# A change to a kernel

A Trainium2 kernel in raw Bass. Each change is traced through the code before it is run; then its result is given, and at the end why.

## The inputs

From the reference program:

~~~python
D_MODEL = 1024
BATCH = 1
SEQ = 256
DEPTH = 2
EPS = 1e-6
BLOCK_Q = 128
D_FF = 2816
GLA_HEADS = 4
GLA_DK = 64
GLA_DV = 128
GLA_GATE_RANK = 16
GLA_GATE_NORMALIZER = 16.0
GLA_CHUNK = 64
FOX_HEADS = 8
FOX_DH = 64
DSA_HEADS = 16
DSA_DH = 64
DSA_LATENT = 256
IDX_HEADS = 8
IDX_DIM = 64
TOPK_MAX = 256
T5_BUCKETS = 32
T5_MAX_DIST = 128
N_EVEN = (DEPTH + 1) // 2
N_ODD = DEPTH // 2
EVEN_SIZES = (GLA_HEADS * GLA_DK, GLA_HEADS * GLA_DK, GLA_HEADS * GLA_DV, GLA_HEADS * GLA_DV, GLA_GATE_RANK,
              FOX_HEADS * FOX_DH, FOX_HEADS * FOX_DH, FOX_HEADS * FOX_DH, FOX_HEADS)
ODD_SIZES = (DSA_HEADS * DSA_DH, DSA_LATENT, IDX_HEADS * IDX_DIM, IDX_DIM, IDX_HEADS)
D_IN_EVEN = sum(EVEN_SIZES)
D_IN_ODD = sum(ODD_SIZES)
EVEN_SPLITS = tuple(int(v) for v in np.cumsum(EVEN_SIZES)[:-1])
ODD_SPLITS = tuple(int(v) for v in np.cumsum(ODD_SIZES)[:-1])
D_MIX_EVEN = GLA_HEADS * GLA_DV + FOX_HEADS * FOX_DH
D_MIX_ODD = DSA_HEADS * DSA_DH
N_HEADS = 8
def setup_inputs(seed=0):
    out = dict(first_inputs(seed))
    for name, value in second_inputs(seed + 1).items():
        if name != "x":
            out[name + "_2"] = value
    return out
def setup_inputs(seed=0):
    import zlib
    import numpy as np
    out = dict(_drawn_inputs(seed))
    spreads = {}
    factors = {'gla_b_gate': 5.069,
     'gla_norm_g': 3.243,
     'mla_kv_norm_g': 8.0,
     'final_norm_g': 2.691,
     'conv_dw_b_2': 7.91,
     'conv_ln_g_2': 26.032,
     'conv_ln_b_2': 24.769}
    for name, (base, spread) in spreads.items():
        noise = np.random.default_rng([zlib.crc32(name.encode()), seed]).standard_normal(out[name].shape)
        drawn = base * np.exp(spread * noise) if base else spread * noise
        out[name] = __import__('jax').numpy.asarray(drawn.astype(out[name].dtype))
    for name, factor in factors.items():
        out[name] = (out[name] * factor).astype(out[name].dtype)
    return out
~~~

## The kernel

This version passes the check below. Parts that the changes do not touch are left out, as marked.

~~~python
import math
from contextlib import ExitStack
import numpy as np
import concourse.bass as bass
from concourse import mybir
ALU = mybir.AluOpType
ACT = mybir.ActivationFunctionType
F32 = mybir.dt.float32
F32R = mybir.dt.float32r
I32 = mybir.dt.int32
P = 128
T = 256
TB = T // P
D = 1024
KT = D // P
# ... lines 16 to 31 left out
CT = CW // P
# ... lines 33 to 36 left out
BIAS_COLS = 384
# ... lines 38 to 43 left out
V_NORM, V_FINAL, V_GLA, V_MLA, V_MIXG, V_MIXB, V_FFNG, V_FFNB = 0, 48, 56, 57, 59, 75, 91, 107
# ... lines 45 to 67 left out
        self.sem, self.first, self.times, self.total = sem, {}, {}, 0
# ... lines 69 to 71 left out
    def at(self, stage, n=None):
        return self.first[stage] + (self.times[stage] if n is None else n)
def shifted(value, turn, per_turn):
    return value if turn is None else turn * per_turn + value
def build(nc, A, out, upto=None):
    ctx = ExitStack()
    def sb(name, shape, dt=F32):
        return ctx.enter_context(nc.sbuf_tensor(name, shape, dt))
    def signal(name):
        return Signal(ctx.enter_context(nc.semaphore(name)))
    STAGES = [("rms", "rms0"), ("ffn", "ffn0"), ("rms", "rms1"), ("even", "even"), ("rms", "rms2"), ("ffn", "ffn1"),
# ... lines 83 to 87 left out
    if upto is not None:
        STAGES = STAGES[:[s for _, s in STAGES].index(upto) + 1]
    KIND = {s: k for k, s in STAGES}
    CHUNKS_OF = {"ffn": 2 * FF_STEPS + 4 * len(DOWN["ffn"]), "sq": FF2_STEPS + 4 * len(DOWN["sq"]), "even": 16, "odd": 11, "mix": 26}
    base, n_chunks = {}, 0
    for kind, s in STAGES:
        base[s] = n_chunks
        n_chunks += CHUNKS_OF.get(kind, 0)
    raw = sb("raw", [P, RING, CHUNK])
    wh = sb("wh", [P, RING, CHUNK], F32R)
    wl = sb("wl", [P, RING, CHUNK], F32R)
    x = sb("x", [P, KT, T])
    xn = sb("xn", [P, KT, T])
# ... lines 101 to 106 stand in the diff
    vecT = sb("vecT", [P, 4, P])
    adaT = sb("adaT", [P, 2, 2, 48])
    fold = sb("fold", [P, 4, 2, KT])
    epsc = sb("epsc", [P, 2])
    early = sb("early", [P, 1])
    bias_rows = nc.dram_tensor("bias_rows", (16, BIAS_COLS), F32)
    nm = sb("nm", [P, 4, 2])
    rs = sb("rs", [P, 4, 2])
    ri = sb("ri", [P, 4, 2])
    cmask = sb("cmask", [P, 384])
    tri = sb("tri", [P, P])
    trib = sb("trib", [P, P], I32)
    wsm = sb("wsm", [P, KT, 136])
    bfox = sb("bfox", [P, 1])
# ... lines 121 to 126 left out
        def __init__(self, at=0):
# ... lines 128 to 147 left out
    glow = c.take(T)
    at_z = c.at
    zs, za, gk = c.take(2 * T), c.take(2 * T), c.take(2 * T)
    fz, fa, fsum = c.take(T), c.take(T), c.take(T)
# ... lines 152 to 169 left out
    kix, wix = c.take(T), c.take(T)
# ... lines 171 to 207 left out
    c = Carver(9 * 1024)
    bt = c.take(16 + 2 * BIAS_COLS)
    xin = c.take(TB * D, "p (b d) -> p b d", b=TB)
    rows = c.take(4 * P, "p (a d) -> p a d", a=4)
# ... lines 212 to 217 stand in the diff
    loaded = [signal(f"loaded{i}") for i in range(RING)]
    hi_made = signal("hi_made")
    lo_made = signal("lo_made")
    chunk_used = signal("chunk_used")
# ... lines 222 to 224 left out
    const_made = signal("const_made")
    setup_pe = signal("setup_pe")
    vec_made = signal("vec_made")
    x_ready = signal("x_ready")
# ... lines 229 to 234 stand in the diff
    xl_made = signal("xl_made")
    right_out = signal("right_out")
    a_made = signal("a_made")
    b_made = signal("b_made")
# ... lines 239 to 247 left out
    gla_act = signal("gla_act")
    gla_dve = signal("gla_dve")
# ... lines 250 to 253 left out
    mla_act = signal("mla_act")
# ... lines 255 to 270 left out
    ada_summed = signal("ada_summed")
# ... lines 272 to 285 left out
    cen_made = signal("cen_made")
    ln_made = signal("ln_made")
# ... lines 288 to 290 left out
    stored = signal("stored")
    x_ready.plan("in", 4)
    x_of, xstage, heads_of = {}, "in", {}
# ... lines 294 to 300 stand in the diff
                xh_made.plan(s, KT)
                xl_made.plan(s, KT)
            else:
                x_ready.plan(s, KT)
                xstage = s
        if kind == "even":
# ... lines 307 to 309 left out
            x_ready.plan(s, 4)
# ... lines 311 to 319 left out
        if kind == "mod":
            for g in (xn_made, xh_made, xl_made):
                g.plan(s, KT)
        if kind == "mix":
# ... lines 324 to 326 left out
            conv_made.plan(s, CONV_K * 2)
            for g, n in ((rope_pe, 4), (rope_dve, 4), (ao_made, 4), (cln_pe, 2), (cln_act, 3 + CT), (cln_dve, 1 + CT),
                         (xh_made, 1 + 2 + 4), (xl_made, 1 + 2 + 4), (merged, 4), (y_out, 4), (x_ready, 4)):
# ... lines 330 to 336 stand in the diff
            y_out.plan(s, KT)
        if s in heads_of:
            for g in (score_made, ns_made, p_made, pn_made, pt_made, pt_out, pv_made):
# ... lines 340 to 351 left out
    def xr(stage, k):
        src = x_of[stage]
# ... lines 354 to 358 left out
    def vec(tile, row):
        return vecT[:, tile, row:row + 1]
# ... lines 361 to 369 left out
    M_ACT = {n: i + 1 for i, n in enumerate(["small", *(f"wuk{i}" for i in four), "widx",
# ... lines 371 to 435 left out
    def _(sp):
# ... lines 437 to 445 left out
        for name, pattern, row, tile in t0:
            src = A[name].rearrange(pattern, d=P)
            sp.dma_start(rows[row:row + src.shape[0], tile, :], src).then_inc(in_loaded.sem, 16)
        for l in range(2):
            src = A["conv_dw_w_2"][l].rearrange("j (k d) -> (j k) d", d=P)
# ... lines 451 to 461 left out
        def load(c, src, view, turn=None, per_turn=0):
# ... lines 463 to 525 left out
        def sp_odd(s):
            for n, col in enumerate(ODD_COLS):
# ... lines 528 to 531 left out
                if n == 4:
# ... lines 533 to 536 left out
                    src = bass.AP(bias_rows, 0, [[1, P], [BIAS_COLS, 16], [1, T]])
# ... lines 538 to 571 left out
    def _(pool):
# ... lines 573 to 592 left out
        for at in (0, 256):
# ... lines 594 to 635 left out
        def pool_rope():
# ... lines 637 to 639 left out
            for i in range(2):
# ... lines 641 to 644 left out
                src = ang
                for part in TWO_PI:
                    link(pool.tensor_scalar(part_turns, turns, part, None, ALU.mult))
                    link(pool.tensor_tensor(red, src, part_turns, ALU.subtract))
                    src = red
# ... lines 650 to 675 left out
    def _(pe):
# ... lines 677 to 683 left out
        def pe_setup():
            pe.wait_ge(const_made.sem, N_IDENT)
            pe.wait_ge(x_loaded.sem, 16 * TB)
# ... lines 687 to 699 left out
        def pe_table():
            pe.wait_ge(const_made.sem, N_CONST)
            pe.wait_ge(table_loaded.sem, 16 * 2)
            pe.wait_ge(root_made.sem, 1)
            pe.matmul(bank[0][0:16, 0:BIAS_COLS], bt[0:32, 0:16], bt[0:32, 16:16 + BIAS_COLS], start=True,
                      stop=True).then_inc(setup_pe.sem, 1)
        def pe_rms(s):
            pe_stats(s, range(6 if KIND.get(x_of[s]) == "ffn" else 0, KT))
        def pe_stats(s, tiles):
# ... lines 709 to 720 stand in the diff
            per = n_in * STEP_BODY
            def pair(o, k, hi_w, lo_w, halves, start, stop):
                pe.matmul(o[:, 0:T], lo_w, halves[:, 0, :], start=start, stop=False, skip_group_check=True)
                return pe.matmul(o.rearrange("p (h t) -> p h t", h=2), hi_w, halves, start=False, stop=stop, skip_group_check=True)
# ... lines 725 to 773 left out
        def pe_chunk(s, n, c, tokens_out):
# ... lines 775 to 777 left out
            for m in range(2):
                for k in range(KT):
                    o = bank[2 + n % 2][:, m * T:(m + 1) * T]
                    if tokens_out:
                        tok = slice(m * P, (m + 1) * P)
                        col = slice(k * T, (k + 1) * T)
# ... lines 784 to 900 left out
        def pe_even(s, moving):
            c0 = base[s]
            def small():
# ... lines 904 to 910 stand in the diff
                for b in range(TB):
                    o = bank[7][:, b * T:(b + 1) * T]
                    pe.matmul(o, glow[0:16, b * P:(b + 1) * P], wgate[0:16, :], start=True, stop=False)
                    last = pe.matmul(o, ones[0:1, :], bgate[0:1, :], start=False, stop=True)
                last.then_inc(gla_pe.sem, 1)
            def cumulate():
                pe.wait_ge(gla_dve.sem, G_DVE["gk"])
                for m in range(2):
                    for b in range(TB):
# ... lines 920 to 922 left out
            def turn_keys():
                pe.wait_ge(gla_dve.sem, G_DVE["decayed"])
# ... lines 925 to 928 left out
            def scores():
                pe.wait_ge(gla_act.sem, G_ACT["keT"])
# ... lines 931 to 936 left out
            def chunk_states():
                pe.wait_ge(gla_dve.sem, G_DVE["A"])
# ... lines 939 to 960 left out
            def norm():
                pe.wait_ge(gla_act.sem, G_ACT["osq"])
# ... lines 963 to 974 left out
            pe.wait_ge(gla_dve.sem, G_DVE["o"])
            pe.wait_ge(gla_dve.sem, G_DVE["fsum"])
            pe_pairs(s)
            pe_out(s, c0 + 12)
        def pe_odd(s, moving):
            c0 = base[s]
            def turn_wuk():
                pe.wait_ge(mla_loaded.sem, 16)
                for g in range(4):
                    for j in range(4):
                        m = 4 * (g % 2) + j
                        last = pe.transpose(bank[QUAD[g]][:, j * P:(j + 1) * P], wuk[:, m, (g // 2) * P:(g // 2 + 1) * P], ident[:, :])
# ... lines 987 to 993 stand in the diff
                last.then_inc(mla_pe.sem, 1)
            def cnorm():
                pe.wait_ge(mla_act.sem, M_ACT["csq"])
                for l in range(2):
                    last = pe.matmul(bank[7][:, 0:T], ones[:, :], csq[:, l * T:(l + 1) * T], start=(l == 0), stop=(l == 1))
                last.then_inc(mla_pe.sem, 1)
            def index():
                pe_ada("ffn2")
                pe.wait_ge(mla_act.sem, M_ACT["small"])
                for b in range(TB):
                    last = pe.transpose(bank[6][:, b * 8:(b + 1) * 8], wix[0:8, b * P:(b + 1) * P], ident[0:8, 0:8])
                last.then_inc(mla_pe.sem, 1)
                pe.wait_ge(proj_out.sem, proj_out.at(s, 2))
                for h in range(8):
                    pe.wait_ge(mla_act.sem, M_ACT[f"relu{h - 4}"] if h >= 4 else M_ACT["widx"])
                    b = bank[QUAD[h % 4]]
                    for o, qt, kt in ((b[:, 0:P], slice(0, P), slice(0, P)), (b[:, P:384], slice(P, T), slice(0, T))):
                        last = pe.matmul(o, in_slots(O_QI, h)[:, qt], kix[half(h), kt], start=True, stop=True)
                    last.then_inc(mla_pe.sem, 1)
            def keys():
                pe.wait_ge(mla_act.sem, M_ACT["relu7"])
# ... lines 1015 to 1022 left out
            def values():
                pe.wait_ge(wuv_loaded.sem, 16 * 2)
                for g in range(4):
                    pe.wait_ge(mla_act.sem, M_ACT[f"K{g}"])
# ... lines 1027 to 1048 left out
        def pe_mix(s, moving):
# ... lines 1050 to 1078 left out
            for n in range(4):
# ... lines 1080 to 1087 left out
                for m in range(4):
                    for k in range(4):
                        at = slice(k * 512 + m * P, k * 512 + (m + 1) * P)
                        kk = 4 * (n // 2) + k
                        last = three(bank[first + m // 2][:, (m % 2) * T:(m % 2 + 1) * T], wh[:, c % RING, at], wl[:, c % RING, at],
                                     xh[:, kk, :], xl[:, kk, :], start=(k == 0), stop=(k == 3))
                last.then_inc(chunk_used.sem, 1)
            pe_out(s, c0 + 22)
        def pe_ln(s):
# ... lines 1097 to 1104 stand in the diff
                    pe.wait_ge(x_ready.sem, x_ready.at(xstage, k + 1))
                    for b in range(TB):
                        last = pe.transpose(bank[2 * q + b][:, (k % 4) * P:(k % 4 + 1) * P], x[:, k, b * P:(b + 1) * P], ident[:, :])
                last.then_inc(out_made.sem, 1)
        pe_setup()
        moving = None
        for (_, before), (kind, s) in zip([(None, None)] + STAGES, STAGES):
            if kind == "rms":
                pe_rms(s)
                if before == "ffn1":
# ... lines 1115 to 1130 left out
    def _(act):
        def hi(c, turn=None, per_turn=0):
# ... lines 1133 to 1138 left out
            act.activation(wh[:, c % RING, at], raw[:, c % RING, at], ACT.Copy).then_inc(hi_made.sem, 1)
        def act_setup():
            for q in range(4):
                act.wait_ge(setup_pe.sem, q + 1)
                act.activation(x[:, 2 * q:2 * q + 2, :].rearrange("p k t -> p (k t)"), bank[q][:, :], ACT.Copy).then_inc(x_ready.sem, 1)
        def act_table():
            rows8 = bt[0:16, 16 + BIAS_COLS:16 + 2 * BIAS_COLS]
            act.wait_ge(setup_pe.sem, 6)
            act.activation(rows8, bank[0][0:16, 0:BIAS_COLS], ACT.Copy, scale=8.0).then_inc(act_step.sem, 1)
            act.wait_ge(act_step.sem, 1)
            act.dma_start(bias_rows.ap(), rows8).then_inc(bias_stored.sem, 16)
        def act_squares(s, tiles):
            for k in tiles:
                act.wait_ge(x_ready.sem, xr(s, k))
# ... lines 1153 to 1158 stand in the diff
            act_squares(s, range(6 if KIND.get(x_of[s]) == "ffn" else 0, KT))
# ... lines 1160 to 1167 stand in the diff
            for k in range(KT):
                act.wait_ge(xn_made.sem, xn_made.at(s, k + 1))
                act.activation(xh[:, k, :], xn[:, k, :], ACT.Copy).then_inc(xh_made.sem, 1)
            if s == "rms0":
# ... lines 1172 to 1174 left out
        def act_ffn(s):
# ... lines 1176 to 1178 left out
            def step(i, st, turn):
                c = c0 + n_in * st
                mine = slice(2 * i, 2 * i + 2) if turn is None else bass.ds(i * 2, 2)
                if n_in == 1:
                    act.wait_ge(chunk_used.sem, shifted(c + 1, turn, per))
                    first = 2 + 2 * (st % 3)
                    act.activation(qa, psum[:, first:first + 2, T:2 * T], ACT.Copy).then_inc(right_out.sem, 1)
                    hi(c + RING, turn, per)
                    act.wait_ge(h_made.sem, shifted(h_made.at(s, st + 1), turn, STEP_BODY))
                    act.activation(hx[:, mine, 0, :], qh, ACT.Copy).then_inc(hh_made.sem, 1)
# ... lines 1189 to 1192 left out
                act.activation(ra, psum[:, 4:6, T:2 * T], ACT.Copy).then_inc(right_out.sem, 1)
# ... lines 1194 to 1206 left out
            for g, j, c, _, _ in down_chunks(s):
                if KIND[s] == "sq" and j == len(DOWN["sq"]) - 1:
                    act.wait_ge(chunk_used.sem, c + 1)
                    for m in range(2):
# ... lines 1211 to 1213 left out
                        act.activation(qy[:, k % 4, :], bank[2 * (g % 2) + m][:, 0:T], ACT.Identity,
                                       scale=ada(int(s[2:]), 5, k, 1)).then_inc(y_out.sem, 1)
# ... lines 1216 to 1256 left out
        def act_pairs(s):
# ... lines 1258 to 1266 left out
            def evacuate(h):
                act.wait_ge(pt_made.sem, pt_made.at(s, h + 1))
                act.activation(pt[:, h % 4, :], bank[6 + h % 2][:, 0:384], ACT.Copy).then_inc(pt_out.sem, 1)
            def upper(p):
                act.wait_ge(pv_made.sem, pv_made.at(s, 2 * p + 2))
                act.activation(xh[:, X_TILE[s] + p, :], bank[p % 2][:, 0:T], ACT.Copy).then_inc(xh_made.sem, 1)
# ... lines 1273 to 1281 left out
        def act_even(s):
            c0 = base[s]
            act.wait_ge(bias_stored.sem, 16)
# ... lines 1285 to 1291 stand in the diff
            def log_sigmoid():
                act.wait_ge(gla_dve.sem, G_DVE["fabs"])
                link(act.activation(za, za, ACT.Exp, scale=-1.0))
                link(act.activation(fa[32:40, :], fa[32:40, :], ACT.Exp, scale=-1.0))
                act.activation(za, za, ACT.Ln, bias=1.0).then_inc(gla_act.sem, 1)
                act.activation(fa[32:40, :], fa[32:40, :], ACT.Ln, bias=1.0).then_inc(gla_act.sem, 1)
            def cumulated():
                act.wait_ge(gla_pe.sem, G_PE["G"])
                act.activation(gs.rearrange("p m t -> p (m t)"), bank[7][:, :], ACT.Copy).then_inc(gla_act.sem, 1)
            def decays():
                act.wait_ge(gla_act.sem, G_ACT["gs"])
# ... lines 1303 to 1305 left out
                for m in range(2):
                    for ch in range(4):
                        end = (ch + 1) * CH
                        act.activation(eke[:, m, end - CH:end], gs[:, m, end - CH:end], ACT.Exp, scale=-1.0,
                                       bias=gs[:, m, end - 1:end])
                act.activation(egl, gs[:, :, CH - 1::CH], ACT.Exp).then_inc(gla_act.sem, 1)
            def keys():
                act.wait_ge(gla_pe.sem, G_PE["kt"])
                act.activation(keT.rearrange("p b m d -> p (b m d)"), bank[7][:, :], ACT.Copy).then_inc(gla_act.sem, 1)
            def squares():
                act.wait_ge(gla_pe.sem, G_PE["o"])
                act.activation(osq[:, 0:512], bank[6][:, :], ACT.Square)
                act.activation(osq[:, 512:1024], bank[7][:, :], ACT.Square).then_inc(gla_act.sem, 1)
            def norm():
                act.wait_ge(gla_pe.sem, G_PE["ostat"])
                act.activation(oroot[:, 0:512], bank[4][:, :], ACT.Sqrt, scale=1.0 / DV, bias=epsc[:, 0:1])
                act.activation(oroot[:, 512:1024], bank[5][:, :], ACT.Sqrt, scale=1.0 / DV, bias=epsc[:, 0:1]).then_inc(gla_act.sem, 1)
            def halves():
                act.wait_ge(chunk_used.sem, c0 + 12)
                act.wait_ge(gla_dve.sem, G_DVE["o"])
                act.activation(xh[:, 0:4, :].rearrange("p (a b) t -> p a b t", b=2), osq.rearrange("p (b a t) -> p a b t", a=2, b=2),
                               ACT.Copy).then_inc(xh_made.sem, 1)
# ... lines 1328 to 1336 left out
        def act_odd(s):
            c0 = base[s]
            act.wait_ge(ada_summed.sem, ada_summed.at("ffn2"))
            def turn_wuk():
                for g in range(4):
                    act.wait_ge(mla_pe.sem, M_PE[f"wuk{g}"])
# ... lines 1343 to 1350 stand in the diff
            def cnorm():
                act.wait_ge(mla_pe.sem, M_PE["cstat"])
                act.activation(root[:, :], bank[7][:, 0:T], ACT.Sqrt, scale=1.0 / LAT, bias=epsc[:, 0:1]).then_inc(mla_act.sem, 1)
            def index():
                act.wait_ge(mla_pe.sem, M_PE["widx"])
                act.activation(wixT.rearrange("p b h -> p (b h)"), bank[6][:, 0:16], ACT.Copy, scale=8 ** -0.5).then_inc(mla_act.sem, 1)
                for h in range(8):
# ... lines 1358 to 1360 left out
                    act.activation(rl[:, h % 2, :], bank[QUAD[h % 4]][:, 0:384], ACT.Relu, scale=SCALE).then_inc(mla_act.sem, 1)
            def keys():
                for g in range(4):
                    act.wait_ge(mla_pe.sem, M_PE[f"K{g}"])
                    act.activation(KTm[:, 2 * g:2 * g + 2, :].rearrange("p m t -> p (m t)"), bank[QUAD[g]][:, :], ACT.Copy).then_inc(mla_act.sem, 1)
            def values():
                for g in range(4):
                    act.wait_ge(mla_pe.sem, M_PE[f"V{g}"])
                    act.activation(Vm[:, g // 2, (g % 2) * 512:(g % 2 + 1) * 512], bank[QUAD[g]][:, :], ACT.Copy).then_inc(mla_act.sem, 1)
# ... lines 1370 to 1378 left out
        def act_rope():
            for dst, at in ((sinT, 1), (cosT, 3)):
                act.wait_ge(rope_made.sem, at)
                act.activation(dst, red, ACT.Sin).then_inc(rope_made.sem, 1)
        def act_mod(s, before):
            i = MODS.index(s)
            act.wait_ge(fold_made.sem, i // 2 + 1)
            for k in range(KT):
                act.wait_ge(xn_made.sem, xn_made.at(s, k + 1))
                act.activation(xh[:, k, :], xn[:, k, :], ACT.Identity, bias=fold[:, i, 1, k:k + 1]).then_inc(xh_made.sem, 1)
            hi(base[s] + 2)
        def act_ln_bias(s):
            if s == "final":
                return
            l, b = int(s[2]), V_MIXB if s[3] == "a" else V_FFNB
            for k in range(KT):
                act.wait_ge(ln_made.sem, ln_made.at(s, k + 1))
                act.activation(x[:, k, :], x[:, k, :], ACT.Identity, bias=vec(0, b + KT * l + k)).then_inc(x_ready.sem, 1)
        def act_mix(s):
# ... lines 1398 to 1407 left out
            act.activation(xh[:, 0:4, :], ao, ACT.Copy).then_inc(xh_made.sem, 1)
            act.wait_ge(cln_pe.sem, cln_pe.at(s, 1))
            act.activation(cmu, bank[6][:, 0:T], ACT.Copy, scale=1.0 / CW).then_inc(cln_act.sem, 1)
# ... lines 1411 to 1414 left out
            act.activation(root[:, :], bank[7][:, 0:T], ACT.Sqrt, scale=1.0 / CW, bias=epsc[:, 1:2]).then_inc(cln_act.sem, 1)
            for ct in range(CT):
                act.wait_ge(cln_dve.sem, cln_dve.at(s, 2 + ct))
                act.activation(ctmp[:, ct, :], cacc[:, ct, :], ACT.Silu, bias=vec(1, V_CLNB + 4 * l + ct)).then_inc(cln_act.sem, 1)
            for q in range(2):
                act.wait_ge(cln_act.sem, cln_act.at(s, 5 + 2 * q))
                act.activation(xh[:, 4 + 2 * q:6 + 2 * q, :], ctmp[:, 2 * q:2 * q + 2, :], ACT.Copy).then_inc(xh_made.sem, 1)
            hi(c0 + 19 + RING)
            for i in range(4):
# ... lines 1424 to 1426 left out
                act.activation(xh[:, 2 * i:2 * i + 2, :], xn[:, 2 * i:2 * i + 2, :], ACT.Copy).then_inc(xh_made.sem, 1)
# ... lines 1428 to 1430 left out
        def act_scaled(s, c0, l, part):
            for j in range(4):
                act.wait_ge(chunk_used.sem, c0 + j + 1)
                if j >= 2:
                    act.wait_ge(x_ready.sem, x_ready.at(s, j - 1))
                for m in range(2):
                    last = act.activation(yt[:, j % 2, m * T:(m + 1) * T], bank[2 + j % 2][:, m * T:(m + 1) * T], ACT.Identity,
                                          scale=ada(l, part, 2 * j + m, 1))
                last.then_inc(y_out.sem, 1)
# ... lines 1440 to 1452 stand in the diff
            for q in range(2):
                act.wait_ge(out_made.sem, q + 1)
                act.activation(xin[:, 0, q * 512:(q + 1) * 512], bank[2 * q][:, :], ACT.Copy).then_inc(out_copied.sem, 1)
        act_setup()
        for kind, s in STAGES:
            if kind == "rms":
# ... lines 1459 to 1475 left out
    def _(dve):
        def lo(c, turn=None, per_turn=0):
# ... lines 1478 to 1480 left out
            at = wide(c) if turn is None else slice(0, CHUNK)
            dve.tensor_tensor(wl[:, c % RING, at], raw[:, c % RING, at], wh[:, c % RING, at].bitcast(F32), ALU.subtract).then_inc(lo_made.sem, 1)
# ... lines 1483 to 1487 left out
            dve.wait_ge(vec_made.sem, 1)
        def xrest(s, k):
            dve.wait_ge(xh_made.sem, xh_made.at(s, k + 1))
# ... lines 1491 to 1510 stand in the diff
            c0 = base[s]
            per = n_in * STEP_BODY
            def step(i, st, turn):
                c = c0 + n_in * st
                mine = slice(2 * i, 2 * i + 2) if turn is None else bass.ds(i * 2, 2)
                if n_in == 1:
                    first = 2 + 2 * (st % 3)
                    dve.wait_ge(right_out.sem, shifted(right_out.at(s, st + 1), turn, STEP_BODY))
                    dve.tensor_tensor(qa, psum[:, first:first + 2, 0:T], qa, ALU.add).then_inc(a_made.sem, 1)
                    dve.wait_ge(a_made.sem, shifted(a_made.at(s, st + 1), turn, STEP_BODY))
                    dve.scalar_tensor_tensor(out=flat(qh), in0=flat(qa), scalar=0.0, in1=flat(qa), op0=ALU.max,
                                             op1=ALU.mult).then_inc(h_made.sem, 1)
                    lo(c + RING, turn, per)
                    dve.wait_ge(hh_made.sem, shifted(hh_made.at(s, st + 1), turn, STEP_BODY))
                    dve.tensor_tensor(hx[:, mine, 1, :], qh, hx[:, mine, 0, :].bitcast(F32), ALU.subtract).then_inc(hl_made.sem, 1)
# ... lines 1526 to 1529 left out
                dve.tensor_tensor(ra, psum[:, 4:6, 0:T], ra, ALU.add).then_inc(a_made.sem, 1)
                lo(c + RING, turn, per)
                dve.wait_ge(right_out.sem, shifted(right_out.at(s, 2 * st + 2), turn, 2 * STEP_BODY))
                dve.tensor_tensor(rb, psum[:, 6:8, 0:T], rb, ALU.add).then_inc(b_made.sem, 1)
                dve.wait_ge(act_made.sem, shifted(act_made.at(s, st + 1), turn, STEP_BODY))
                dve.wait_ge(b_made.sem, shifted(b_made.at(s, st + 1), turn, STEP_BODY))
                dve.tensor_tensor(fh, fs, rb, ALU.mult).then_inc(h_made.sem, 1)
                lo(c + 1 + RING, turn, per)
                dve.wait_ge(hh_made.sem, shifted(hh_made.at(s, st + 1), turn, STEP_BODY))
                dve.tensor_tensor(hx[:, mine, 1, :], fh, hx[:, mine, 0, :].bitcast(F32), ALU.subtract).then_inc(hl_made.sem, 1)
# ... lines 1540 to 1543 left out
            for g, j, c, _, _ in down_chunks(s):
                if j == len(DOWN[KIND[s]]) - 1:
# ... lines 1546 to 1555 left out
                    for m in range(2):
                        k = 2 * g + m
                        scale = 0.5 if KIND[s] == "ffn" else ada(int(s[2:]), 5, k, 1)
# ... lines 1559 to 1601 left out
        def dve_pairs(s):
# ... lines 1603 to 1620 left out
            def rest(p):
# ... lines 1622 to 1624 left out
                dve.tensor_tensor(xl[:, t, :], bank[p % 2][:, 0:T], xh[:, t, :].bitcast(F32), ALU.subtract).then_inc(xl_made.sem, 1)
# ... lines 1626 to 1634 left out
        def dve_out(s, c0):
            for j in range(4):
                dve.wait_ge(chunk_used.sem, c0 + j + 1)
                xs = x[:, 2 * j:2 * j + 2, :].rearrange("p k t -> p (k t)")
                dve.tensor_tensor(xs, bank[2 + j % 2][:, :], xs, ALU.add).then_inc(x_ready.sem, 1)
                if j < 3:
                    lo(c0 + j + RING)
        def dve_even(s):
            c0 = base[s]
# ... lines 1644 to 1650 stand in the diff
                dve.scalar_tensor_tensor(out=za, in0=zs, scalar=-1.0, in1=zs, op0=ALU.mult, op1=ALU.max).then_inc(gla_dve.sem, 1)
                dve.scalar_tensor_tensor(out=fa[32:40, :], in0=fz[32:40, :], scalar=-1.0, in1=fz[32:40, :], op0=ALU.mult,
                                         op1=ALU.max).then_inc(gla_dve.sem, 1)
            def log_sigmoid():
                dve.wait_ge(gla_act.sem, G_ACT["lnf"])
                dve.scalar_tensor_tensor(out=gk, in0=zs, scalar=0.0, in1=za, op0=ALU.min, op1=ALU.subtract).then_inc(gla_dve.sem, 1)
                link(dve.scalar_tensor_tensor(out=fz[32:40, :], in0=fz[32:40, :], scalar=0.0, in1=fa[32:40, :], op0=ALU.min,
                                              op1=ALU.subtract))
                dve.tensor_tensor_scan(fsum[32:40, :], onesT[32:40, :], fz[32:40, :], 0.0, ALU.mult, ALU.add).then_inc(gla_dve.sem, 1)
            def decayed():
                dve.wait_ge(gla_act.sem, G_ACT["decays"])
# ... lines 1662 to 1665 left out
                dve.tensor_tensor(flat(ke), pj[:, E_K, :], flat(eke), ALU.mult).then_inc(gla_dve.sem, 1)
                dve.wait_ge(gla_dve.sem, G_DVE["decayed"])
                link(dve.memset(AT[:, :, :], 0.0))
            def scores():
# ... lines 1670 to 1674 left out
                last.then_inc(gla_dve.sem, 1)
# ... lines 1676 to 1710 left out
        def dve_odd(s):
# ... lines 1712 to 1744 left out
            def mask():
# ... lines 1746 to 1748 left out
                dve.tensor_tensor(dm, dm, cmask[:, :], ALU.add).then_inc(mla_dve.sem, 1)
# ... lines 1750 to 1757 left out
        def dve_ada(s):
# ... lines 1759 to 1762 left out
            dve.tensor_scalar(adaT[:, l, 1, at], adaT[:, l, 0, at], 1.0, None, ALU.add).then_inc(ada_made.sem, 1)
        def dve_fold(l):
# ... lines 1765 to 1767 left out
            for n, (g, b) in enumerate(norms):
                i = 2 * l + n
                dve.tensor_tensor(fold[:, i, 0, :], vecT[:, 0, g:g + KT], part(3 * n + 1, 1), ALU.mult)
                if b is None:
                    last = dve.tensor_copy(fold[:, i, 1, :], part(3 * n, 0))
                else:
                    link(dve.tensor_tensor(fold[:, i, 1, :], vecT[:, 0, b:b + KT], part(3 * n + 1, 1), ALU.mult))
                    last = dve.tensor_tensor(fold[:, i, 1, :], fold[:, i, 1, :], part(3 * n, 0), ALU.add)
            last.then_inc(fold_made.sem, 1)
# ... lines 1777 to 1795 stand in the diff
                return
            l, g = int(s[2]), V_MIXG if s[3] == "a" else V_FFNG
            for k in range(KT):
                scaled(x, g + KT * l, k).then_inc(ln_made.sem, 1)
        def dve_mix(s):
            l, c0 = int(s[3:]), base[s]
            if s == "mix0":
                dve.wait_ge(ada_summed.sem, ada_summed.at("ffn3"))
            taps = [(j, ct) for j in range(CONV_K) for ct in range(2)]
            def convolve(count):
                for j, ct in taps[:count]:
                    n = j * 2 + ct
                    w, src = vec(2 + l, j * CT + ct), hpad[:, ct, j:j + T]
                    acc = bank[1][:, ct * T:(ct + 1) * T]
                    if j == 0:
                        dve.wait_ge(glu_made.sem, glu_made.at(s))
                        dve.tensor_scalar(acc, src, w, vec(1, V_DWB + 4 * l + ct), ALU.mult, ALU.add).then_inc(conv_made.sem, 1)
                    else:
                        dve.wait_ge(conv_made.sem, conv_made.at(s, n - 1))
                        dve.scalar_tensor_tensor(out=cacc[:, ct, :] if j == CONV_K - 1 else acc, in0=src, scalar=w, in1=acc,
                                                 op0=ALU.mult, op1=ALU.add).then_inc(conv_made.sem, 1)
                del taps[:count]
            def gated():
# ... lines 1819 to 1821 left out
                dve.tensor_tensor(hpad[:, :, CONV_K - 1:], tiles(0), tiles(2), ALU.mult).then_inc(glu_made.sem, 1)
# ... lines 1823 to 1861 left out
            def merge(n):
                dve.wait_ge(chunk_used.sem, c0 + 20 + n + 1)
                for q in range(2):
# ... lines 1865 to 1867 left out
                    dve.tensor_tensor(m, m, t, ALU.add).then_inc(merged.sem, 1)
                for i in (2 * n, 2 * n + 1):
                    dve.wait_ge(xh_made.sem, xh_made.at(s, 3 + i + 1))
                    at = slice(2 * i, 2 * i + 2)
                    dve.tensor_tensor(xl[:, at, :], xn[:, at, :], xh[:, at, :].bitcast(F32), ALU.subtract).then_inc(xl_made.sem, 1)
# ... lines 1873 to 1875 left out
            for ct in range(CT):
                dve.scalar_tensor_tensor(out=cacc[:, ct, :], in0=cacc[:, ct, :], scalar=vec(1, V_CLNG + 4 * l + ct), in1=rstd[:, :],
                                         op0=ALU.mult, op1=ALU.mult).then_inc(cln_dve.sem, 1)
            for q in range(2):
                dve.wait_ge(xh_made.sem, xh_made.at(s, 2 + q))
                dve.tensor_tensor(xl[:, 4 + 2 * q:6 + 2 * q, :], ctmp[:, 2 * q:2 * q + 2, :],
                                  xh[:, 4 + 2 * q:6 + 2 * q, :].bitcast(F32), ALU.subtract).then_inc(xl_made.sem, 1)
# ... lines 1883 to 1889 left out
            dve.wait_ge(x_ready.sem, x_ready.at(x_of[s]))
            for j in range(4):
                dve.wait_ge(y_out.sem, y_out.at(s, j + 1))
                xs = flat(x[:, 2 * j:2 * j + 2, :])
                dve.scalar_tensor_tensor(out=xs, in0=xs, scalar=ALPHA, in1=yt[:, j % 2, :], op0=ALU.mult, op1=ALU.add).then_inc(x_ready.sem, 1)
# ... lines 1895 to 1906 stand in the diff
        dve_setup()
        lo(0)
        for (_, before), (kind, s) in zip([(None, None)] + STAGES, STAGES):
            if kind == "rms":
                dve_rms(s)
                if before == "ffn1":
                    dve_ada(before)
# ... lines 1914 to 1947 left out
~~~

## The check

Each version is built for the chip and then run in the instruction-level simulator with its race detector on. The run must end, and the outputs must be finite and agree with the reference within bounds. A version can fail by a data race, a semaphore race, a deadlock, NaN or inf, wrong values, a read of memory that it has not written, or a refusal by the build. The simulator fills memory that was never written with NaN and refuses most reads of bytes that still belong to an earlier tile.

## Change 1, to the kernel above

~~~diff
--- before.py
+++ after.py
@@ -101,6 +101,7 @@
     xx = sb("xx", [P, KT, 2, T], F32R)
     xh, xl = xx[:, :, 0, :], xx[:, :, 1, :]
     root = sb("root", [P, T])
+    col = sb("col", [P, 2, TB])
     rstd = sb("rstd", [P, T])
     ident = sb("ident", [P, P])
     ones = sb("ones", [P, P])
@@ -212,6 +213,7 @@
     psum = ctx.enter_context(nc.psum_tensor("bank", [P, 8, 512], F32))
     bank = [psum[:, i, :] for i in range(8)]
     STAT = 6
+    RSTD = bank[STAT][:, T:2 * T]
     ADA_BANK = {"ffn0": 0, "ffn1": 7, "ffn2": 7, "ffn3": 0}
     SCORES = (4, 5, 2, 3)
     QUAD = (0, 1, 4, 5)
@@ -229,6 +231,8 @@
     sq_made = signal("sq_made")
     stat_made = signal("stat_made")
     root_made = signal("root_made")
+    inv_made = signal("inv_made")
+    spread = signal("spread")
     rstd_made = signal("rstd_made")
     xn_made = signal("xn_made")
     xh_made = signal("xh_made")
@@ -294,7 +298,7 @@
     for kind, s in STAGES:
         x_of[s] = xstage
         if kind == "rms":
-            for g, n in ((sq_made, KT), (stat_made, 1), (root_made, 1), (rstd_made, 1)):
+            for g, n in ((sq_made, KT), (stat_made, 1), (root_made, 1), (inv_made, 1), (spread, 1), (rstd_made, int(s == "final"))):
                 g.plan(s, n)
             if s != "final":
                 xn_made.plan(s, KT)
@@ -330,7 +334,7 @@
                 g.plan(s, n)
             xstage = s
         if kind == "ln":
-            for g, n in ((stat_made, 2), (root_made, 2), (cen_made, 4), (sq_made, 4), (rstd_made, 1), (ln_made, KT), (x_ready, KT)):
+            for g, n in ((stat_made, 2), (root_made, 1), (inv_made, 1), (spread, 1), (cen_made, 4), (sq_made, 4), (rstd_made, 1), (ln_made, KT), (x_ready, KT)):
                 g.plan(s, n)
             xstage = s
         if kind == "sq":
@@ -709,12 +713,24 @@
             for k in tiles:
                 if KIND[s] == "rms":
                     pe.wait_ge(sq_made.sem, sq_made.at(s, k + 1))
+                    last = token_sums(k, k == 0, k == KT - 1)
                 else:
                     pe.wait_ge(x_ready.sem, xr(s, k))
-                src = xn if KIND[s] == "rms" else x
-                last = pe.matmul(bank[STAT][:, 0:T], ones[:, :], src[:, k, :], start=(k == 0), stop=(k == KT - 1))
+                    last = pe.matmul(bank[7][:, 0:T], ones[:, :], x[:, k, :], start=(k == 0), stop=(k == KT - 1))
             if tiles[-1] == KT - 1:
                 last.then_inc(stat_made.sem, 1)
+                if KIND[s] == "rms":
+                    pe_spread(s)
+        def token_sums(k, start, stop):
+            for b in range(TB):
+                last = pe.matmul(bank[STAT][:, b:b + 1], xn[:, k, b * P:(b + 1) * P], ones[:, 0:1], start=(start and b == 0), stop=stop,
+                                 skip_group_check=True)
+            return last
+        def pe_spread(s):
+            pe.wait_ge(inv_made.sem, inv_made.at(s))
+            for b in range(TB):
+                last = pe.matmul(RSTD[:, b * P:(b + 1) * P], col[:, 1, b:b + 1].broadcast_to((P, P)), ident[:, :], start=True, stop=True)
+            last.then_inc(spread.sem, 1)
         def pe_ffn(s, moving):
             n_in, steps = ffn_chunks(s)
             c0 = base[s]
@@ -904,7 +920,7 @@
                 pe.wait_ge(wsm_loaded.sem, 16 * 5)
                 for k in range(KT):
                     pe.wait_ge(xn_made.sem, xn_made.at(moving, k + 1))
-                    last = pe.matmul(bank[STAT][0:40, 0:T], wsm[:, k, 0:40], xn[:, k, :], start=(k == 0), stop=(k == KT - 1))
+                    last = pe.matmul(bank[0][0:40, 0:T], wsm[:, k, 0:40], xn[:, k, :], start=(k == 0), stop=(k == KT - 1))
                 last.then_inc(small_made.sem, 1)
             def z():
                 pe.wait_ge(gla_act.sem, G_ACT["glow"])
@@ -987,7 +1003,7 @@
                     last.then_inc(mla_pe.sem, 1)
             def small():
                 pe.wait_ge(wsm_loaded.sem, 16 * 8)
-                for o, cols in ((bank[6][:, 0:T], slice(0, P)), (bank[6][0:8, T:2 * T], slice(P, P + 8))):
+                for o, cols in ((bank[7][:, 0:T], slice(0, P)), (bank[7][0:8, T:2 * T], slice(P, P + 8))):
                     for k in range(KT):
                         pe.wait_ge(xn_made.sem, xn_made.at(moving, k + 1))
                         last = pe.matmul(o, wsm[:, k, cols], xn[:, k, :], start=(k == 0), stop=(k == KT - 1))
@@ -1097,8 +1113,9 @@
             pe_stats(s, range(6 if s[3] == "b" else 0, KT))
             for k in range(KT):
                 pe.wait_ge(sq_made.sem, sq_made.at(s, k // 2 + 1))
-                last = pe.matmul(bank[7][:, 0:T], ones[:, :], xn[:, k, :], start=(k == 0), stop=(k == KT - 1))
+                last = token_sums(k, k == 0, k == KT - 1)
             last.then_inc(stat_made.sem, 1)
+            pe_spread(s)
         def pe_store():
             for q in range(2):
                 for k in range(4 * q, 4 * q + 4):
@@ -1153,6 +1170,9 @@
                 act.activation(xn[:, k, :], x[:, k, :], ACT.Square).then_inc(sq_made.sem, 1)
         def fetch(func):
             act.activation(early[:, :], epsc[:, 0:1], func)
+        def act_rstd(s):
+            act.wait_ge(spread.sem, spread.at(s))
+            act.activation(rstd[:, :], RSTD, ACT.Copy).then_inc(rstd_made.sem, 1)
         def act_rms(s):
             if s != "rms0":
                 fetch(ACT.Sqrt)
@@ -1160,8 +1180,9 @@
             if s == "rms0":
                 hi(0)
             act.wait_ge(stat_made.sem, stat_made.at(s))
-            act.activation(root[:, :], bank[STAT][:, 0:T], ACT.Sqrt, scale=1.0 / D, bias=epsc[:, 0:1]).then_inc(root_made.sem, 1)
+            act.activation(col[:, 0, :], bank[STAT][:, 0:TB], ACT.Sqrt, scale=1.0 / D, bias=epsc[:, 0:1]).then_inc(root_made.sem, 1)
             if s == "final":
+                act_rstd(s)
                 return
             if KIND[NEXT[s]] == "ffn":
                 fetch(ACT.Silu)
@@ -1285,7 +1306,7 @@
             act.wait_ge(ada_summed.sem, ada_summed.at("ffn0"))
             def small():
                 act.wait_ge(small_made.sem, 1)
-                act.activation(glow[0:16, :], bank[STAT][0:16, 0:T], ACT.Copy).then_inc(gla_act.sem, 1)
+                act.activation(glow[0:16, :], bank[0][0:16, 0:T], ACT.Copy).then_inc(gla_act.sem, 1)
             def z():
                 act.wait_ge(gla_pe.sem, G_PE["z"])
                 act.activation(zs, bank[7][:, :], ACT.Copy).then_inc(gla_act.sem, 1)
@@ -1343,8 +1364,8 @@
                     act.activation(wukT[:, g // 2, (g % 2) * 512:(g % 2 + 1) * 512], bank[QUAD[g]][:, :], ACT.Copy).then_inc(mla_act.sem, 1)
             def small():
                 act.wait_ge(mla_pe.sem, M_PE["small"])
-                act.activation(kix, bank[6][:, 0:T], ACT.Copy)
-                act.activation(wix[0:8, :], bank[6][0:8, T:2 * T], ACT.Copy).then_inc(mla_act.sem, 1)
+                act.activation(kix, bank[7][:, 0:T], ACT.Copy)
+                act.activation(wix[0:8, :], bank[7][0:8, T:2 * T], ACT.Copy).then_inc(mla_act.sem, 1)
             def csquares():
                 act.wait_ge(proj_out.sem, proj_out.at(s, O_C + 1))
                 act.activation(csq, pj[:, O_C, :], ACT.Square).then_inc(mla_act.sem, 1)
@@ -1440,13 +1461,12 @@
                 if j < 3:
                     hi(c0 + j + RING)
         def act_ln(s):
-            act.wait_ge(stat_made.sem, stat_made.at(s, 1))
-            act.activation(rstd[:, :], bank[6][:, 0:T], ACT.Copy, scale=1.0 / D).then_inc(root_made.sem, 1)
             for q in range(4):
                 act.wait_ge(cen_made.sem, cen_made.at(s, q + 1))
                 act.activation(xn[:, 2 * q:2 * q + 2, :], x[:, 2 * q:2 * q + 2, :], ACT.Square).then_inc(sq_made.sem, 1)
             act.wait_ge(stat_made.sem, stat_made.at(s, 2))
-            act.activation(root[:, :], bank[7][:, 0:T], ACT.Sqrt, scale=1.0 / D, bias=epsc[:, 1:2]).then_inc(root_made.sem, 1)
+            act.activation(col[:, 0, :], bank[STAT][:, 0:TB], ACT.Sqrt, scale=1.0 / D, bias=epsc[:, 1:2]).then_inc(root_made.sem, 1)
+            act_rstd(s)
             if s == STAGES[-1][1]:
                 act_ln_bias(s)
         def act_store():
@@ -1491,20 +1511,20 @@
             dve.tensor_tensor(xl[:, k, :], xn[:, k, :], xh[:, k, :].bitcast(F32), ALU.subtract).then_inc(xl_made.sem, 1)
         def dve_rms(s):
             dve.wait_ge(root_made.sem, root_made.at(s))
-            dve.reciprocal(rstd[:, :], root[:, :]).then_inc(rstd_made.sem, 1)
+            dve.reciprocal(col[:, 1, :], col[:, 0, :]).then_inc(inv_made.sem, 1)
             if s == "final":
                 return
-            dve.wait_ge(rstd_made.sem, rstd_made.at(s))
+            dve.wait_ge(spread.sem, spread.at(s))
             for k in range(KT):
-                scaled(xn, V_NORM + int(s[3:]) * KT, k).then_inc(xn_made.sem, 1)
+                scaled(xn, V_NORM + int(s[3:]) * KT, k, RSTD).then_inc(xn_made.sem, 1)
                 if k >= 1:
                     xrest(s, k - 1)
             xrest(s, KT - 1)
             if s == "rms0":
                 lo(1)
             lo(base[s] + 2)
-        def scaled(dst, gain, k):
-            return dve.scalar_tensor_tensor(out=dst[:, k, :], in0=x[:, k, :], scalar=vec(0, gain + k), in1=rstd[:, :],
+        def scaled(dst, gain, k, rstd=rstd[:, :]):
+            return dve.scalar_tensor_tensor(out=dst[:, k, :], in0=x[:, k, :], scalar=vec(0, gain + k), in1=rstd,
                                             op0=ALU.mult, op1=ALU.mult)
         def dve_ffn(s):
             n_in, steps = ffn_chunks(s)
@@ -1644,7 +1664,7 @@
             dve.wait_ge(ada_summed.sem, ada_summed.at("ffn0"))
             def small():
                 dve.wait_ge(small_made.sem, 1)
-                dve.tensor_scalar(fz[32:40, :], bank[STAT][32:40, 0:T], bfox[32:40, 0:1], None, ALU.add).then_inc(gla_dve.sem, 1)
+                dve.tensor_scalar(fz[32:40, :], bank[0][32:40, 0:T], bfox[32:40, 0:1], None, ALU.add).then_inc(gla_dve.sem, 1)
             def z():
                 dve.wait_ge(gla_dve.sem, G_DVE["fz"])
                 dve.wait_ge(gla_act.sem, G_ACT["z"])
@@ -1777,19 +1797,20 @@
         def dve_mod(s, before):
             i = MODS.index(s)
             dve.wait_ge(fold_made.sem, i // 2 + 1)
-            dve.wait_ge(rstd_made.sem, rstd_made.at(before))
+            dve.wait_ge(spread.sem, spread.at(before))
             def rest(k):
                 dve.wait_ge(xh_made.sem, xh_made.at(s, k + 1))
                 dve.scalar_tensor_tensor(out=xl[:, k, :], in0=xn[:, k, :], scalar=fold[:, i, 1, k:k + 1], in1=xh[:, k, :].bitcast(F32),
                                          op0=ALU.add, op1=ALU.subtract).then_inc(xl_made.sem, 1)
             for k in range(KT):
-                dve.scalar_tensor_tensor(out=xn[:, k, :], in0=x[:, k, :], scalar=fold[:, i, 0, k:k + 1], in1=rstd[:, :],
+                dve.scalar_tensor_tensor(out=xn[:, k, :], in0=x[:, k, :], scalar=fold[:, i, 0, k:k + 1], in1=RSTD,
                                          op0=ALU.mult, op1=ALU.mult).then_inc(xn_made.sem, 1)
                 if k >= 1:
                     rest(k - 1)
             rest(KT - 1)
             lo(base[s] + 2)
         def dve_ln_gain(s):
+            dve.wait_ge(rstd_made.sem, rstd_made.at(s))
             if s == "final":
                 for k in range(KT):
                     scaled(x, V_FINAL, k).then_inc(x_ready.sem, 1)
@@ -1895,12 +1916,13 @@
                 if j < 3:
                     lo(c0 + 22 + j + RING)
         def dve_ln(s):
-            dve.wait_ge(root_made.sem, root_made.at(s, 1))
+            dve.wait_ge(stat_made.sem, stat_made.at(s, 1))
             for q in range(4):
                 xs = x[:, 2 * q:2 * q + 2, :]
-                last = dve.tensor_tensor(xs, xs, rstd[:, :].unsqueeze(1).broadcast_to((P, 2, T)), ALU.subtract).then_inc(cen_made.sem, 1)
-            dve.wait_ge(root_made.sem, root_made.at(s, 2))
-            dve.reciprocal(rstd[:, :], root[:, :]).then_inc(rstd_made.sem, 1)
+                dve.scalar_tensor_tensor(out=xs, in0=bank[7][:, 0:T].unsqueeze(1).broadcast_to((P, 2, T)), scalar=-1.0 / D, in1=xs,
+                                         op0=ALU.mult, op1=ALU.add).then_inc(cen_made.sem, 1)
+            dve.wait_ge(root_made.sem, root_made.at(s))
+            dve.reciprocal(col[:, 1, :], col[:, 0, :]).then_inc(inv_made.sem, 1)
             if s == STAGES[-1][1]:
                 dve.wait_ge(rstd_made.sem, rstd_made.at(s))
                 dve_ln_gain(s)
~~~

### Trace

1. The diff, hunk by hunk.
- Adds SBUF `col` [P, 2, 2] fp32, 16 bytes per partition.
- Names `RSTD`: bank 6, columns 256 to 511.
- Adds semaphores `inv_made` and `spread`.
- rms plan: both get 1, and `rstd_made` drops to `int(s == "final")`. ln plan: `root_made` 2 to 1, both new signals 1.
- `pe_stats`: rms sums go to bank 6 columns 0 and 1; ln means move to bank 7. `token_sums` and `pe_spread` are new.
- Even `small`: bank 6 to bank 0 (PE, ACT, DVE). Odd `small`: bank 6 to bank 7 (PE, ACT).
- `pe_ln`: squares use `token_sums`, then the spread.
- ACT: `act_rstd` is new; Sqrt now writes `col[:, 0, :]`; the mean copy is gone.
- DVE: the reciprocal is on `col`; `scaled` and `dve_mod` read `RSTD`; `dve_ln_gain` waits `rstd_made`; `dve_ln` centers from bank 7.

2. `token_sums` values. With k=0, b=0 the output is bank 6 column 0, lhsT is `xn[:, 0, 0:128]` and rhs is `ones[:, 0:1]`, so each output partition holds one token's sum. `start` is true for (0,0) only. Is column 1 wrong because (0,1) has no start? The Trainium skill's PSUM page says `first_mm` clears the bits of the whole bank and a later matmul without it overwrites where they are clear. Thus (0,1) overwrites; (3,0), (3,1) and (7,1) add. One start in the bank suits these interleaved sums, and the values are right.

3. `pe_spread`. lhsT is `col[:, 1, b:b+1].broadcast_to((P, P))`, rhs is `ident`. Element [i, t] is the sum over p of col[p]·ident[p, t], so col[t], the same on all 128 partitions. Stationary and moving operands are fp32 in SBUF. The output is 128 columns inside bank 6: 256:384 for b=0, 384:512 for b=1. Both have start=True, and b=1's clear removes bits but not data. The column sums were already consumed, because `inv_made` follows Sqrt. `ident` was covered by `wait_ge(const_made.sem, N_IDENT)`.

4. The rms chain: PE `stat_made` → ACT Sqrt, `root_made` → DVE reciprocal, `inv_made` → PE spread → DVE. Can PE block for ever on `inv_made`? In stage rms0 DVE runs setup and `lo(0)`. ACT issues `hi(0)` before waiting `stat_made`, and PE raises `stat_made` before waiting `inv_made`. No cycle is visible. For rms after ffn, tiles 0 to 5 end with `tiles[-1]` below 7, so no spread is issued there; the call over 6 and 7 issues it once. The `spread` count per stage is 1, as planned. `dve_ada` comes after `dve_rms`, so it does not hold back `inv_made`.

5. The ln chain: stats in bank 7 raise `stat_made` to at(s, 1). DVE computes `bank7 * (-1/1024) + x` for q=0..3. ACT squares after each `cen_made`; PE sums squares into bank 6 at k//2+1, so k=7 waits for 4. Then at(s, 2), Sqrt, one `root_made`, reciprocal, spread. The count of 1 for `root_made` matches the removed first increment. The mean copy's wait was replaced by the direct `stat_made` wait. The DVE operands are one PSUM and one SBUF input with an immediate, which is legal. PE writes bank 6 while DVE may read bank 7: different banks.

6. `rstd_made`: rms increments only for "final" through `act_rstd`, plan 1. ln increments once, plan 1. `dve_ln_gain` waits it before reading SBUF `rstd`. `dve_rms` and `dve_mod` no longer wait it. The remaining printed use in `dve_ln` under the last-stage test follows the same increment. The default argument `rstd=rstd[:, :]` is evaluated in the enclosing scope, where the tensor exists.

7. Lifetime of `RSTD`. DVE reads it for k=0..7, and the last read raises `xn_made` 8. In ffn, bank 6 belongs to the second input chunk (`psum[:, 6:8, ...]`), while the first uses banks 4 and 5. In sq, banks 6 and 7 come at st=2. Those loops on PE are left out; if a chunk spans all k, its waits on the moving tiles cover `xn_made` 8. In even, printed projections use `bank[2 + n % 2]`, and `small` left bank 6 so that its first matmul at k=0 does not meet the reads of k=1..7. Odd's `small` left bank 6 too.

8. `col` reuse. ACT writes `col[:, 0]` in a later stage only after sums of new x, which follow the earlier spread and therefore the earlier reciprocal. DVE rewrites `col[:, 1]` after PE's spread was awaited. PE's read and DVE's write are ordered.

9. ACT and DVE on bank 6 in ln. ACT: `act.wait_ge(spread.sem, ...)`, copy of `RSTD`. DVE in `dve_mod`: `dve.wait_ge(spread.sem, spread.at(before))`, then reads `RSTD`. Nothing orders them. Both are reads of unchanged bytes, so there is no data race. Yet the Trainium skill's PSUM page states that ACT-read with DVE-read on one bank × quadrant raises a collision on the chip. Whether the simulator's detector counts read against read is not settled by the code. This stays open.

10. Even `small` in bank 0. The nearest earlier users are ffn down tiles with `bank[2 * (g % 2) + m]`; group 2 lands in x tiles 4 and 5, and `small` waits `xn_made`, which follows all x. `ADA_BANK["ffn0"]` is also 0, and the call of `pe_ada("ffn0")` is left out. ACT reads partitions 0:16 and DVE 32:40, which are different quadrants. Open only through left-out lines.

11. Odd `small` in bank 7. `index()` starts with `pe_ada("ffn2")`, whose bank is 7, and only then waits `M_ACT["small"]`. Is ACT's copy of `kix` and `wix` finished by then? `M_ACT` lists small first, then the four wuk. PE's order between `small` and `index`, and who raises `proj_out`, are left out. If ACT evacuates projections after its `small`, a PE wait on such an evacuation closes this; otherwise it is a write during a read. `cnorm` waits `csq` on ACT, whose FIFO position depends on the left-out list. The bank's earlier ada user, "ffn1", is handled in the rms stage after ffn1. Since `index` still handles ffn2, stage ffn2 lies between that rms and odd.

12. Weighing. Arithmetic, counts and operand legality close. Two places remain: ACT and DVE reading bank 6 together in ln, which is not a race on bytes, and the shared bank 7 in odd, whose ordering sits in left-out lines. No printed line proves a wrong byte. The riskiest new access is DVE's read of `RSTD` in PSUM, and its producer is closed by `dve.wait_ge(spread.sem, spread.at(before))`. The forecast is a pass with real doubt; a failure would most likely be a data race or bank conflict.

Verdict before the run: it passes the check (chance of passing: 57 in 100).

### Result

The version failed with a data race.

~~~text
PsumBankConflict: PSUM bank conflict (core 0): PE WRITE(bank) and the earlier Activation READ(bank) both use PSUM bank 7, partitions 0-31, and nothing orders them: the earlier instruction is Activation instruction #420 and engine PE is only synchronized with Activation instructions through #415.
Prior Instruction I-13405 : ACT Activation out=[dt.float32@arena_set+3840:[[20480, 8], [1, 256]]] in=[dt.float32@bank_set+3840:[[4096, 8], [1, 256]], 0, 1, 0] func=ActivationFunctionType.Copy  update:S[mla_act]++1
Current Instruction I-5742 :  PE Matmult wait:S[ada_summed]>=36 out=[dt.float32@bank_set+3840:[[4096, 128], [1, 1]]] in=[dt.float32@ones_set:[[128, 128], [1, 1]], dt.float32@arena_set+17408:[[20480, 128], [1, 128]]] start_tensor_calc=True stop_tensor_calc=True tile_size=(128, 128) tile_position=(0, 0) 
~~~

## Trying a fix

Step 11 found it: Activation #420 is `small`'s `wix` copy (3840 is bank 7, column 256), while PE, synchronized only through #415, starts `pe_ada("ffn2")`. `M_ACT["small"]` must be awaited first. Step 9's unordered ACT and DVE reads of bank 6 get `rstd_made` too.

~~~diff
--- before.py
+++ after.py
@@ -1015,6 +1015,6 @@
                 last.then_inc(mla_pe.sem, 1)
             def index():
+                pe.wait_ge(mla_act.sem, M_ACT["small"])
                 pe_ada("ffn2")
-                pe.wait_ge(mla_act.sem, M_ACT["small"])
                 for b in range(TB):
                     last = pe.transpose(bank[6][:, b * 8:(b + 1) * 8], wix[0:8, b * P:(b + 1) * P], ident[0:8, 0:8])
@@ -1799,4 +1799,5 @@
             dve.wait_ge(fold_made.sem, i // 2 + 1)
             dve.wait_ge(spread.sem, spread.at(before))
+            dve.wait_ge(rstd_made.sem, rstd_made.at(before))
             def rest(k):
                 dve.wait_ge(xh_made.sem, xh_made.at(s, k + 1))
~~~

The moved wait covers both copies out of bank 7, since ACT is in order, and no count changes. ACT's `small` needs `M_PE["small"]`, likely raised before `index`, so a deadlock is unlikely. In ln, `act_rstd` waits only for `spread`, so the added DVE wait ends. The main risk is a second bank conflict in a later stage that the first one hid, most likely around the new uses of banks 6 and 7 in ln. Chance of passing: 77 in 100.

The patched version passed the check.

The run confirms the patched order on bank 7, where `M_ACT["small"]` now precedes `pe_ada("ffn2")`, though not on a chip. That wait cures the reported conflict and gives up an overlap of ACT's copies with PE's matmuls. That the current matmul belongs to `pe_ada("ffn2")` rests on its left-out body. The `rstd_made` wait holds DVE behind ACT's copy in ln. No run tested it alone, so whether the check needs it is not shown.

## Why change 1 failed

The checker wants one engine's write to a bank and quadrant ordered against another engine's access there. The Trainium skill's PSUM page gives the chip's rule: a TensorE write and a ScalarE access overlapping there raise `PSUM_COLLISION` and can return wrong data. Before the change `small` used bank 6, so `pe_ada("ffn2")` never met it in bank 7. A chip would be harmed whenever the two overlap.

The trace in hindsight. Step 11 reached the very pair and then left it open, supposing that a PE wait on a later projection evacuation might close it. Nothing printed supplied such a wait before `pe_ada("ffn2")`; the printed wait on `proj_out` in `index()` comes after it. The suspicion deserved far more weight. The wait in `index()` used to guard `wix` and the reuse of bank 6 by the transposes after it. It needed an earlier place once the small result moved.

Step 12 asked for a proven wrong byte. A bank conflict needs only one bank and quadrant with no order between engines.

Step 9 raised ACT and DVE both reading `RSTD` in ln, which the PSUM page calls a collision. The patched version orders the pair by making `dve_mod` wait for `rstd_made`. The message says nothing about that pair, so whether the checker would have refused it stays open.

To carry over. When a change moves a PSUM result to another bank, list every other access to the new bank and check each against the result's write and its reads. Where two different engines touch the same quadrant, a wait or a chain of waits must order the two accesses, whichever comes first. A wait placed only before the use of the copied data may come too late for that.
